# Transformer block with indexed latent attention, gated spatial mixing and routed experts

A Trainium2 kernel in raw Bass, and a series of changes to it. Each change is traced through the code, then its result is given.

The kernel runs in phases: `mixers` computes the latent attention and the spatial gating, `routing` picks `TK = 4` of 32 experts for each token, `experts` runs the expert layers, and `combine` adds the four result rows of each token. Within a phase every engine has its own program, and only semaphores order one engine against another. In `experts` a loop `Fori(1, NE)` on each engine overlaps the gather, the two products and the scatter of neighbouring experts, with single buffers such as `xg`, `y`, `row_in` and `row_out`. Weights arrive in the units of `ring`, and the products use the eight PSUM banks. Loads count 16 on their semaphore, and a compute instruction that signals counts 1.

## The inputs

The reference program's inputs, by name, type and shape:

~~~text
x: float32 [1, 512, 1024]
norm1_g: float32 [1024]
w_in: float32 [1024, 3524]
q_lat_g: float32 [256]
w_uq: float32 [256, 8, 128]
q_norm_g: float32 [128]
kv_norm_g: float32 [128]
w_uv: float32 [8, 128, 64]
w_q_idx: float32 [256, 4, 64]
k_idx_g: float32 [64]
gmlp_v_g: float32 [128]
w_spatial: float32 [4, 128, 128]
b_spatial: float32 [4, 128]
w_proj_a: float32 [512, 1024]
w_proj_b: float32 [512, 1024]
w_out: float32 [1024, 1024]
norm2_g: float32 [1024]
w_router: float32 [1024, 32]
b_router: float32 [32]
w_exp1: float32 [32, 1024, 2048]
b_exp1: float32 [32, 2048]
w_exp2: float32 [32, 1024, 1024]
b_exp2: float32 [32, 1024]
~~~

## The kernel

This version passes the check below. Parts that the changes do not touch are left out, as marked.

~~~python
from contextlib import ExitStack
import concourse.bass as bass
from concourse import mybir
P = 128
D = 1024
S = 512
NT = S // P
KD = D // P
G = 4
H = 8
QR = 256
KVR = 128
HV = 64
IH = 4
ID = 64
TOPK = 128
NE = 32
TK = 4
DE = 1024
LIMIT = 7.0
ALPHA = 1.702
EPS = 1e-6
OFF_U, OFF_V, OFF_LAT = 0, 512, 1024
LAT = QR + KVR + ID + IH
C_KV, C_KI, C_WI = QR, QR + KVR, QR + KVR + ID
OFF_GATE = OFF_LAT + LAT
NEG = -1.0e30
TAKEN = -3.0e38
TAKEN_BELOW = -2.0e38
BIG = 4096.0
UNITS = 12
UW = 2048
NEP = NE + 2
OVER = 15
# ... lines 35 to 38 left out
ALU = mybir.AluOpType
ACT = mybir.ActivationFunctionType
AX = mybir.AxisListType
# ... lines 42 to 49 left out
    def enter(self, turns, per_turn):
        self.first, self.per_turn, self.past = self.n, per_turn, turns * per_turn
# ... lines 52 to 55 left out
def build(nc, x, norm1_g, w_in, q_lat_g, w_uq, q_norm_g, kv_norm_g, w_uv, w_q_idx, k_idx_g,
          gmlp_v_g, w_spatial, b_spatial, w_proj_a, w_proj_b, w_out, norm2_g,
          w_router, b_router, w_exp1, b_exp1, w_exp2, b_exp2, out):
    xn2_rows = nc.dram_tensor("xn2_rows", (S, D), F32, kind="Internal").ap()
    pair_rows = nc.dram_tensor("pair_rows", (S * TK, D), F32, kind="Internal").ap()
    x_rows = x.rearrange("a (t p) d -> p (a t) d", p=P)
    out_rows = out.rearrange("a (t p) d -> p (a t) d", p=P)
    with ExitStack() as whole:
        def keep(name, shape, dt=F32):
            return whole.enter_context(nc.sbuf_tensor(name, shape, dt))
        def sem(name):
            return whole.enter_context(nc.semaphore(name))
        banks = [whole.enter_context(nc.psum_tensor(f"bank{i}", [P, 512], F32)) for i in range(8)]
# ... lines 69 to 78 left out
        def w1_src(e, k):
            return w_exp1[e, k * P:(k + 1) * P, :]
        def w2_src(e, q):
            return w_exp2[e, 2 * q * P:2 * (q + 1) * P, :].rearrange("(k p) n -> p k n", p=P)
        def unit_dst(j):
            return ring[:, j, :] if j < 8 else ring[:, j, :].rearrange("p (k n) -> p k n", k=2)
# ... lines 85 to 100 left out
def mixers(nc, sem, banks, ring, x_sb, ident, ones, cols, wr_sb, br_sb, w_landed, col_of,
# ... lines 102 to 105 left out
    with ExitStack() as ctx:
        def sb(name, shape, dt=F32):
            return ctx.enter_context(nc.sbuf_tensor(name, shape, dt))
# ... lines 109 to 199 left out
        QBLOCKS = [3, 2, 1]
        HALVES = [(b, g) for b in range(NT) for g in range(2)]
        PT_BEFORE = [sum(b + 1 for b, _ in HALVES[:i]) for i in range(len(HALVES) + 1)]
        MV = 16
# ... lines 204 to 220 left out
        def _(sp):
# ... lines 222 to 229 left out
            sp.dma_start(kvg[:, :], kv_norm_g.rearrange("(a p) -> a p", a=1).to_broadcast([P, KVR])
                         ).then_inc(first_loaded, 16)
            sp.dma_start(wqi, w_q_idx.rearrange("(k p) h d -> p k (h d)", p=P)).then_inc(qw_loaded, 16)
            sp.dma_start(wuq, w_uq.rearrange("(k p) h d -> p k (h d)", p=P)).then_inc(qw_loaded, 16)
            sp.dma_start(wsp, w_spatial.rearrange("g t s -> t g s")).then_inc(first_loaded, 16)
            sp.dma_start(w_v, in_cols(OFF_V, 512)).then_inc(v_w_loaded, 16)
            sp.dma_start(w_u, in_cols(OFF_U, 512)).then_inc(u_w_loaded, 16)
            sp.dma_start(bspat[:, :, :].rearrange("p g t -> p (g t)"),
                         b_spatial.rearrange("(a g) t -> a (g t)", a=1).to_broadcast([P, G * P])
                         ).then_inc(small_loaded, 16)
            sp.dma_start(br_sb[:, :], b_router.rearrange("(a n) -> a n", a=1).to_broadcast([P, NE])
                         ).then_inc(small_loaded, 16)
            sp.dma_start(wr_sb[:, :, :], w_router.rearrange("(k p) n -> p k n", p=P)).then_inc(small_loaded, 16)
            sp.wait_ge(wuv_zeroed, 1)
            for h in range(H):
                sp.dma_start(wuv[:, h, HV * (h % 2):HV * (h % 2) + HV], w_uv[h]).then_inc(small_loaded, 16)
            for i in range(4):
                if i == 1:
# ... lines 248 to 274 left out
            for j in (10, 11):
                sp.dma_start(unit_dst(j), w2_src(0, j - 8)).then_inc(w_landed[j], 16)
            sp.wait_ge(pb_ready, KD)
            for j in (8, 9):
                sp.dma_start(unit_dst(j), w2_src(0, j - 8)).then_inc(w_landed[j], 16)
            sp.wait_ge(x2_ready, 2 * NT)
            for j in (0, 1, 2, 3):
                sp.dma_start(unit_dst(j), w1_src(0, j)).then_inc(w_landed[j], 16)
            sp.wait_ge(x_again, 16 * NT)
            sp.wait_ge(small_loaded, 16 * 11)
        @block.gpsimd
        def _(pool):
            pool.memset(vecs[:, :], 0.0).then_inc(vecs_zeroed, 1)
            pool.memset(ident[:, :], 0.0).then_inc(consts_set, 1)
            pool.memset(ones[:, :], 1.0).then_inc(consts_set, 1)
            pool.wait_ge(consts_set, 2)
            pool.affine_select(out=ident[:, :], in_=ident[:, :], compare_op=ALU.not_equal, fill=1.0, base=0,
                               pattern=[[-1, P]], channel_multiplier=1).then_inc(consts_set, 1)
            pool.wait_ge(first_loaded, 16 * 2)
            pool.affine_select(out=wsp, in_=wsp, compare_op=ALU.is_ge, fill=0.0, base=0,
                               pattern=[[0, G], [-1, P]], channel_multiplier=1).then_inc(masked, 1)
            pool.wait_ge(xT_ready, 2 * NT)
            pool.memset(mask[:, 0, 0:P], 0.0).then_inc(masked, 1)
            pool.wait_ge(masked, 2)
            pool.affine_select(out=mask[:, 0, 0:P], in_=mask[:, 0, 0:P], compare_op=ALU.is_ge, fill=NEG,
                               base=0, pattern=[[-1, P]], channel_multiplier=1).then_inc(masked, 1)
            for n, b in enumerate(QBLOCKS):
                pool.wait_ge(score_done, n + 1)
                diag = mask[:, b, b * P:(b + 1) * P]
                pool.affine_select(out=diag, in_=diag, compare_op=ALU.is_ge, fill=NEG,
                                   base=0, pattern=[[-1, P]], channel_multiplier=1).then_inc(masked, 1)
            for i, (b, g) in enumerate(HALVES):
                n = (b + 1) * P
                for h in range(4):
                    hh = 4 * g + h
                    pool.wait_ge(inv_set, i + 1)
                    pool.tensor_scalar(probs[i % 2][:, h, 0:n], probs[i % 2][:, h, 0:n], den[:, b, hh:hh + 1], None,
                                       ALU.mult).then_inc(p_scaled, 1)
        @block.scalar
        def _(act):
            def step(ins):
                ins.then_inc(act_step, 1)
            for t in range(NT):
                act.wait_ge(x_loaded, 16 * NT)
                act.activation(gaT[:, 2 * t:2 * t + 2, :].rearrange("p a b -> p (a b)"), x_sb[:, t, :], ACT.Square,
                               accum_out=ss[:, 12 + t:13 + t]).then_inc(x_squared, 1)
            act.wait_ge(x_root, 1)
# ... lines 322 to 326 left out
            for t in range(NT):
                for j, (a, n) in enumerate(((0, QR), (C_KV, KVR), (C_KI, ID))):
                    act.activation(gaT[:, t, a:a + n], lat_sb[:, t, a:a + n], ACT.Square,
                                   accum_out=ss[:, 4 * j + t:4 * j + t + 1]).then_inc(lat_squared, 1)
            act.wait_ge(lat_mean, 3)
            act.activation(ss[:, 0:12], ss[:, 0:12], ACT.Sqrt).then_inc(lat_root, 1)
# ... lines 333 to 342 left out
            for h in range(H):
# ... lines 344 to 346 left out
                if h >= 2:
                    act.wait_ge(qss_ready, h - 1)
                act.activation(qsq[:, h % 2, :], banks[4 + h % 4][:, :], ACT.Square).then_inc(q_squared, 1)
            act.wait_ge(qss_ready, H)
            act.activation(ss[:, 16:48], banks[0][:, 0:NT * H], ACT.Copy).then_inc(qss_copied, 1)
            act.wait_ge(q_mean, 1)
            act.activation(mx[:, :, :].rearrange("p t h -> p (t h)"), den[:, :, :].rearrange("p t h -> p (t h)"),
                           ACT.Sqrt).then_inc(q_root, 1)
            for t in range(NT):
                act.wait_ge(v_ready, t + 1)
                act.activation(v_sb[:, t, :], banks[4 + t][:, :], ACT.Gelu_apprx_tanh).then_inc(v_gelu, 1)
            for g in range(G):
                act.wait_ge(u_ready, g + 1)
                act.activation(uT[:, g, :], banks[g][:, :], ACT.Gelu_apprx_tanh).then_inc(u_gelu, 1)
            act.wait_ge(v_gelu, NT)
            act.wait_ge(q_scale_set, 1)
            act.wait_ge(lat_squared, 3 * NT)
            for t in range(NT):
                for g in range(G):
                    act.activation(gaT[:, t, g * P:(g + 1) * P], v_sb[:, t, g * P:(g + 1) * P], ACT.Square,
                                   accum_out=ss[:, 16 + 4 * t + g:17 + 4 * t + g]).then_inc(v_squared, 1)
            act.wait_ge(v_mean, 1)
            act.activation(ss[:, 16:32], ss[:, 16:32], ACT.Sqrt).then_inc(v_root, 1)
            for i in range(16):
                act.wait_ge(gate_ready, i + 1)
                if i == 0:
                    act.wait_ge(v_squared, NT * G)
                if i == 12:
                    act.wait_ge(score_done, 3)
                dst = gaT[:, i, :] if i < 8 else gbT[:, i - 8, :]
                act.activation(dst, banks[(4 + i) % 8][:, :], ACT.Sigmoid).then_inc(gate_taken, 1)
            for i, (b, g) in enumerate(HALVES):
# ... lines 379 to 389 left out
                act.wait_ge(yb_ready, j + 1)
                if j == 0:
                    act.wait_ge(pa_ready, KD)
                act.activation(ybT[:, j, :], banks[j][:, :], ACT.Copy).then_inc(yb_taken, 1)
        @block.vector
        def _(dve):
            step = Steps(dve, dve_step)
            def mean(dst, src, n, signal):
                dve.tensor_scalar(dst, src, 1.0 / n, EPS, ALU.mult, ALU.add).then_inc(signal, 1)
            dve.memset(wuv[:, :, :], 0.0).then_inc(wuv_zeroed, 1)
            dve.wait_ge(x_squared, NT)
            mean(ss[:, 12:16], ss[:, 12:16], D, x_root)
            dve.wait_ge(x_root, 2)
            step(dve.reciprocal(ss[:, 12:16], ss[:, 12:16]))
            for t in range(NT):
                dve.tensor_scalar(x_sb[:, t, :], x_sb[:, t, :], ss[:, 12 + t:13 + t], None, ALU.mult
                                  ).then_inc(x_scaled, 1)
            dve.wait_ge(colsT_ready, 1)
            dve.tensor_copy(cols[:, :], banks[7][:, 0:21]).then_inc(cols_set, 1)
# ... lines 409 to 413 left out
                                  banks[j % 4][:, :].rearrange("p (k q) -> p k q", k=4),
                                  cols[:, N1 + 4 * half:N1 + 4 * half + 4].unsqueeze(2).to_broadcast([P, 4, P]),
                                  ALU.mult).then_inc(xT_taken, 1)
            step(dve.tensor_scalar(cols[:, QN:QN + 1], cols[:, QN:QN + 1], KVR ** -0.5, None, ALU.mult))
            dve.wait_ge(lat_squared, 3 * NT)
            for j, n in enumerate((QR, KVR, ID)):
                mean(ss[:, 4 * j:4 * j + 4], ss[:, 4 * j:4 * j + 4], n, lat_mean)
            dve.wait_ge(lat_root, 1)
            step(dve.reciprocal(ss[:, 0:12], ss[:, 0:12]))
            dve.wait_ge(first_loaded, 16 * 2)
            for t in range(NT):
                dve.tensor_scalar(lat_sb[:, t, 0:QR], lat_sb[:, t, 0:QR], ss[:, t:t + 1], None, ALU.mult
                                  ).then_inc(lat_scaled, 1)
            for t in range(NT):
                dve.scalar_tensor_tensor(kv[:, t, :], lat_sb[:, t, C_KV:C_KV + KVR], ss[:, 4 + t:5 + t], kvg[:, :],
                                         ALU.mult, ALU.mult).then_inc(lat_scaled, 1)
            for t in range(NT):
                dve.tensor_scalar(lat_sb[:, t, C_KI:C_KI + ID], lat_sb[:, t, C_KI:C_KI + ID], ss[:, 8 + t:9 + t],
                                  None, ALU.mult).then_inc(lat_scaled, 1)
# ... lines 433 to 442 left out
            for n, b in enumerate(QBLOCKS):
                w = (b + 1) * P
                for h in range(IH):
# ... lines 446 to 449 left out
                    else:
                        ins = dve.scalar_tensor_tensor(acc, relu[:, h, 0:w], widx[:, b, h:h + 1], acc,
                                                       ALU.mult, ALU.add)
                        if h < IH - 1:
                            step(ins)
# ... lines 455 to 470 left out
                dve.tensor_scalar(work, work, TAKEN_BELOW, NEG, ALU.is_gt, ALU.mult).then_inc(mask_set, 1)
            dve.wait_ge(v_squared, NT * G)
            mean(ss[:, 16:32], ss[:, 16:32], P, v_mean)
            dve.wait_ge(v_root, 1)
            step(dve.reciprocal(ss[:, 16:32], ss[:, 16:32]))
            for t in range(NT):
                vt = v_sb[:, t, :].rearrange("p (g n) -> p g n", g=G)
                dve.tensor_tensor(vt, vt, ss[:, 16 + 4 * t:20 + 4 * t].unsqueeze(2).to_broadcast([P, G, P]),
                                  ALU.mult).then_inc(v_scaled, 1)
            dve.wait_ge(small_loaded, 16 * 11)
            dve.wait_ge(u_gelu, G)
            for g in range(G):
                dve.wait_ge(mix_ready, g + 1)
                mixed = banks[4 + g][:, :].rearrange("p (t n) -> p t n", t=NT)
                step(dve.scalar_tensor_tensor(mixed, mixed, cols[:, VG:VG + 1],
                                              bspat[:, g:g + 1, :].to_broadcast([P, NT, P]), ALU.mult, ALU.add))
                dve.tensor_tensor(uT[:, g, :], uT[:, g, :], banks[4 + g][:, :], ALU.mult).then_inc(ya_set, 1)
            for c in range(KD):
                dve.wait_ge(pa_ready, c + 1)
                dve.wait_ge(gate_taken, 16)
                dve.tensor_tensor(gaT[:, c, :], gaT[:, c, :], banks[c][:, :], ALU.mult).then_inc(pa_taken, 1)
            dve.wait_ge(mask_set, 3)
            dve.wait_ge(masked, 6)
            for i, (b, g) in enumerate(HALVES):
# ... lines 495 to 497 left out
                for h in range(4):
                    hh = 4 * g + h
                    dve.wait_ge(s_ready, 4 * i + h + 1)
                    dve.tensor_tensor_reduce(probs[i % 2][:, h, 0:n], banks[h][:, 0:n], mask[:, b, 0:n], 1.0, TAKEN,
                                             ALU.add, ALU.max, mx[:, b, hh:hh + 1]).then_inc(s_masked, 1)
                dve.wait_ge(s_masked, 4 * i + 4)
                dve.scalar_tensor_tensor(mx[:, b, 4 * g:4 * g + 4], mx[:, b, 4 * g:4 * g + 4], -1.0,
# ... lines 505 to 508 left out
            for c in range(KD):
                dve.wait_ge(pb_ready, c + 1)
                step(dve.tensor_tensor(gbT[:, c, :], gbT[:, c, :], banks[4 + c % 4][:, :], ALU.mult))
                dve.tensor_tensor(gaT[:, c, :], gaT[:, c, :], gbT[:, c, :], ALU.add).then_inc(merged, 1)
            for j in range(2 * NT):
                t, n = j // 2, j % 2
                dve.wait_ge(x2_ready, j + 1)
                dve.wait_ge(x_again, 16 * NT)
                dve.tensor_tensor(x_sb[:, t, 512 * n:512 * n + 512], x_sb[:, t, 512 * n:512 * n + 512],
                                  banks[j % 4][:, :], ALU.add).then_inc(x2_taken, 1)
            dve.wait_ge(x2_taken, 2 * NT)
        @block.tensor
        def _(pe):
# ... lines 522 to 618 left out
            for g in range(G):
                pe.wait_ge(gate_taken, 9 + g)
                pe.wait_ge(v_scaled, NT)
                for t in range(NT):
                    last = pe.matmul(banks[4 + g][:, t * P:(t + 1) * P], v_sb[:, t, g * P:(g + 1) * P], wsT[:, g, :],
                                     start=True, stop=True)
                last.then_inc(mix_ready, 1)
# ... lines 626 to 655 left out
                for kt in range(b + 1):
                    pe.wait_ge(pT_taken, PT_BEFORE[i] + kt + 1)
                    last = pe.matmul(banks[6 + g][:, :], kv[:, kt, :], pT[:, kt, :], start=(kt == 0), stop=(kt == b))
                last.then_inc(o_ready, 1)
            for i in range(len(HALVES)):
                scores(i)
                if i >= 1:
                    mix_values(i - 1)
            mix_values(len(HALVES) - 1)
            pe.wait_ge(small_loaded, 16 * 11)
            for j in range(4):
                pe.wait_ge(s_masked, NT * H)
                pe.wait_ge(o_taken, len(HALVES))
                product(banks[j][:, :], [(wuv[:, 2 * j + a, :], oT[:, 2 * j + a, :]) for a in range(2)]
                        ).then_inc(yb_ready, 1)
            pe.wait_ge(pb_loaded, 16)
            pe.wait_ge(yb_taken, 4)
            for c in range(KD):
                if c >= 4:
# ... lines 675 to 679 left out
            for j in range(2 * NT):
                t, n = j // 2, j % 2
                if j >= 4:
                    pe.wait_ge(x2_taken, j - 3)
                product(banks[j % 4][:, :], [(gaT[:, k, t * P:(t + 1) * P], wout[:, k, 512 * n:512 * n + 512])
                                             for k in range(KD)]).then_inc(x2_ready, 1)
def routing(nc, sem, banks, x_sb, ident, ones, cols, N2, wr_sb, br_sb, tab, rk, bias, eq, slot_iota,
            counts, over_flag, xn2_rows, b_exp1, b_exp2):
    with ExitStack() as ctx:
        def sb(name, shape, dt=F32):
            return ctx.enter_context(nc.sbuf_tensor(name, shape, dt))
# ... lines 691 to 717 left out
        def _(sp):
            for part in range(3):
                sp.dma_start(bfull[32 * part:32 * part + 32, 0:2 * DE], b_exp1).then_inc(bias_loaded, 16)
                sp.dma_start(bfull[32 * part:32 * part + 32, 2 * DE:2 * DE + D], b_exp2).then_inc(bias_loaded, 16)
            rows = xn2_rows.rearrange("(t p) d -> p t d", p=P)
            for t in range(NT):
                sp.wait_ge(r_scaled, t + 1)
                sp.dma_start(rows[:, t, :], xs[:, t, :]).then_inc(rows_stored, 16)
            sp.wait_ge(rows_stored, 16 * NT)
        @block.gpsimd
        def _(pool):
            pool.iota(e_iota[:, :], pattern=[[1, NE]], base=0, channel_multiplier=0,
                      allow_small_or_imprecise_dtypes=True).then_inc(r_consts, 1)
            pool.iota(slot_iota[:, :], pattern=[[1, P]], base=0, channel_multiplier=0,
                      allow_small_or_imprecise_dtypes=True).then_inc(r_consts, 1)
            pool.iota(token[:, :], pattern=[[P, NT]], base=-int(BIG), channel_multiplier=1,
                      allow_small_or_imprecise_dtypes=True).then_inc(r_consts, 1)
            pool.iota(pair_row[:, :], pattern=[[TK * P, NT]], base=-int(BIG), channel_multiplier=TK,
                      allow_small_or_imprecise_dtypes=True).then_inc(r_consts, 1)
            pool.memset(before[:, :], 1.0).then_inc(r_consts, 1)
            pool.memset(eq[:, :], 0.0).then_inc(r_consts, 1)
            pool.memset(tab[:, :, :, :], 0.0).then_inc(r_consts, 1)
            pool.memset(rk[:, :, :], -1.0).then_inc(r_consts, 1)
            pool.wait_ge(r_consts, 8)
            pool.affine_select(out=before[:, :], in_=before[:, :], compare_op=ALU.is_gt, fill=0.0, base=0,
                               pattern=[[1, P]], channel_multiplier=-1).then_inc(r_consts, 1)
            for part in range(3):
                pool.wait_ge(r_consts, 9 + part)
                pool.affine_select(out=eq[:, :], in_=eq[:, :], compare_op=ALU.not_equal, fill=1.0, base=-32 * part,
                                   pattern=[[-1, NEP]], channel_multiplier=1).then_inc(r_consts, 1)
        @block.scalar
        def _(act):
            for t in range(NT):
                act.activation(xs[:, t, :], x_sb[:, t, :], ACT.Square, accum_out=r_ss[:, t:t + 1]).then_inc(r_squared, 1)
            act.wait_ge(r_root, 1)
            act.activation(r_ss[:, :], r_ss[:, :], ACT.Sqrt).then_inc(r_root, 1)
            for t in range(NT):
                act.wait_ge(top_set, t + 1)
                act.activation(gate[:, t, :], top[:, t, 0:TK], ACT.Exp, bias=negmax[:, t:t + 1],
                               accum_out=gsum[:, t:t + 1]).then_inc(exp_set, 1)
        @block.vector
        def _(dve):
            step = Steps(dve, r_step)
            dve.wait_ge(r_squared, NT)
            dve.tensor_scalar(r_ss[:, :], r_ss[:, :], 1.0 / D, EPS, ALU.mult, ALU.add).then_inc(r_root, 1)
            dve.wait_ge(r_root, 2)
            step(dve.reciprocal(r_ss[:, :], r_ss[:, :]))
            for t in range(NT):
                dve.tensor_scalar(xs[:, t, :], x_sb[:, t, :], r_ss[:, t:t + 1], None, ALU.mult).then_inc(r_scaled, 1)
            for j in range(2 * NT):
                t, half = j // 2, j % 2
                dve.wait_ge(r_T_ready, j + 1)
                dve.tensor_tensor(xn2T[:, 4 * half:4 * half + 4, t * P:(t + 1) * P],
                                  banks[4 + j % 2][:, :].rearrange("p (k q) -> p k q", k=4),
                                  cols[:, N2 + 4 * half:N2 + 4 * half + 4].unsqueeze(2).to_broadcast([P, 4, P]),
                                  ALU.mult).then_inc(r_T_taken, 1)
            dve.wait_ge(r_consts, 12)
            for t in range(NT):
                dve.wait_ge(route_ready, t + 1)
                step(dve.tensor_tensor(logits[:, t, :], banks[t][:, 0:NE], br_sb[:, :], ALU.add))
                step(dve.max(top[:, t, :], logits[:, t, :]))
                dve.tensor_scalar(negmax[:, t:t + 1], top[:, t, 0:1], -1.0, None, ALU.mult).then_inc(top_set, 1)
                step(dve.max_index(top_at[:, t, :], top[:, t, :], logits[:, t, :]))
                step(dve.tensor_copy(top_col[:, t, :], top_at[:, t, :]))
                for k in range(TK):
                    ins = dve.tensor_scalar(hot[:, t, k, :], e_iota[:, :], top_col[:, t, k:k + 1], None, ALU.is_equal)
                step(ins)
                ins = dve.tensor_reduce(routed[:, t, :], hot[:, t, :, :].rearrange("p k e -> p e k"), AX.X, ALU.add)
                ins.then_inc(routed_set, 1)
            for t in range(NT):
                dve.wait_ge(exp_set, t + 1)
                step(dve.reciprocal(gsum[:, t:t + 1], gsum[:, t:t + 1]))
                step(dve.tensor_scalar(gate[:, t, :], gate[:, t, :], gsum[:, t:t + 1], None, ALU.mult))
                dve.wait_ge(routed_set, t + 1)
                dve.tensor_scalar(tab[:, t, 0, 0:NE], routed[:, t, :], token[:, t:t + 1], None, ALU.mult)
                step(dve.tensor_scalar(tab[:, t, 1, 0:NE], routed[:, t, :], pair_row[:, t:t + 1], None, ALU.mult))
                step(dve.tensor_scalar(tab[:, t, 2, 0:NE], hot[:, t, 0, :], gate[:, t, 0:1], None, ALU.mult))
                for k in range(1, TK):
                    dve.scalar_tensor_tensor(tab[:, t, 1, 0:NE], hot[:, t, k, :], float(k), tab[:, t, 1, 0:NE],
                                             ALU.mult, ALU.add)
                    step(dve.scalar_tensor_tensor(tab[:, t, 2, 0:NE], hot[:, t, k, :], gate[:, t, k:k + 1],
                                                  tab[:, t, 2, 0:NE], ALU.mult, ALU.add))
            for t in range(NT):
                dve.wait_ge(rank_ready, t + 1)
                step(dve.scalar_tensor_tensor(rk[:, t, 0:NE], banks[4 + t][:, 0:NE], 1.0, routed[:, t, :],
                                              ALU.add, ALU.mult))
                step(dve.tensor_scalar(rk[:, t, 0:NE], rk[:, t, 0:NE], -1.0, None, ALU.add))
            dve.wait_ge(count_ready, 1)
            step(dve.tensor_copy(counts[:, :], banks[0][:, 64:64 + NE]))
            step(dve.tensor_reduce(over_f[:, :], counts[:, :], AX.X, ALU.max))
            step(dve.tensor_scalar(over_flag[:, :], over_f[:, :], float(P), None, ALU.is_gt))
            dve.wait_ge(bias_loaded, 16 * 6)
            step(dve.tensor_copy(bias[:, :], bfull[:, :]))
            for part in (1, 2):
                rows = slice(32 * part, 96)
                for r in range(part, 3):
                    rows = slice(32 * r, 32 * r + 32)
                    step(dve.tensor_tensor(bfull[rows, :], bfull[rows, :], bias[rows, :], ALU.subtract))
                    step(dve.tensor_copy(bias[rows, :], bfull[rows, :]))
        @block.tensor
        def _(pe):
            for j in range(2 * NT):
                t, half = j // 2, j % 2
                pe.wait_ge(r_scaled, t + 1)
                if j >= 2:
                    pe.wait_ge(r_T_taken, j - 1)
                for k in range(4):
                    last = pe.transpose(banks[4 + j % 2][:, k * P:(k + 1) * P],
                                        xs[:, t, (4 * half + k) * P:(4 * half + k + 1) * P], ident[:, :])
                last.then_inc(r_T_ready, 1)
            for t in range(NT):
                pe.wait_ge(r_T_taken, 2 * t + 2)
                for k in range(KD):
                    last = pe.matmul(banks[t][:, 0:NE], xn2T[:, k, t * P:(t + 1) * P], wr_sb[:, k, :],
                                     start=(k == 0), stop=(k == KD - 1))
                last.then_inc(route_ready, 1)
            pe.wait_ge(r_consts, 12)
            pe.wait_ge(r_T_taken, 2 * NT)
            for t in range(NT):
                pe.wait_ge(routed_set, t + 1)
                for s in range(t + 1):
                    last = pe.matmul(banks[4 + t][:, 0:NE], before[:, :] if s == t else ones[:, :], routed[:, s, :],
                                     start=(s == 0), stop=(s == t))
                last.then_inc(rank_ready, 1)
            for t in range(NT):
                last = pe.matmul(banks[0][:, 64:64 + NE], ones[:, :], routed[:, t, :], start=(t == 0),
                                 stop=(t == NT - 1))
            last.then_inc(count_ready, 1)
def experts(nc, sem, banks, ring, ident, n2col, tab, rk, bias, eq, slot_iota, counts, over_flag,
            w_landed, unit_dst, xn2_rows, pair_rows, w_exp1, w_exp2):
    with ExitStack() as ctx:
        def sb(name, shape, dt=F32):
            return ctx.enter_context(nc.sbuf_tensor(name, shape, dt))
# ... lines 851 to 857 left out
        xg = sb("xg", [P, D])
        xgT = sb("xgT", [P, KD, P])
        hg = sb("hg", [P, DE])
        hu = sb("hu", [P, DE])
        sg = sb("sg", [P, DE])
        act_sb = sb("act_sb", [P, DE])
        actT = sb("actT", [P, KD, P])
        y = sb("y", [P, D])
        onesb = sb("onesb", [96, P], BF16)
        zero = sb("zero", [P, 1])
        carried = sb("carried", [P, 2])
        def w1_rows(e, k):
            return w_exp1[bass.ds(e, 1), k * P:(k + 1) * P, :].rearrange("a p n -> (a p) n")
        def w2_rows(e, q):
            return w_exp2[bass.ds(e, 1), 2 * q * P:2 * (q + 1) * P, :].rearrange("a (k p) n -> p (a k) n", p=P)
        def gather(pool):
            return pool.indirect_dma_start(out=xg[:, :], out_offset=None, in_=xn2_rows,
                                           in_offset=bass.IndirectOffsetOnAxis(ap=row_in[:, 0:1], axis=0),
                                           bounds_check=S - 1, oob_is_err=False)
        def carry_waits(pool, i, signal):
            pool.tensor_tensor(carried[:, i:i + 1], zero[:, :], zero[:, :], ALU.add).then_inc(signal, 1)
        def scatter(pool):
            return pool.indirect_dma_start(out=pair_rows,
                                           out_offset=bass.IndirectOffsetOnAxis(ap=row_out[:, 0:1], axis=0),
                                           in_=y[:, :], in_offset=None, bounds_check=S * TK - 1, oob_is_err=False)
        e_consts = sem("e_consts")
        gather_carried, scatter_carried = sem("gather_carried"), sem("scatter_carried")
        pick_set, slots_ready, slots_taken = sem("pick_set"), sem("slots_ready"), sem("slots_taken")
        gathered, scattered = sem("gathered"), sem("scattered")
        xT_ready, xT_taken = sem("xgT_ready"), sem("xgT_taken")
        selh_set, sely_set = sem("selh_set"), sem("sely_set")
        w1_used, w2_used = sem("w1_used"), sem("w2_used")
        h_ready, hg_set, hu_set, hgu_set = sem("h_ready"), sem("hg_set"), sem("hu_set"), sem("hgu_set")
        sig_done, act_set = sem("sig_done"), sem("act_set")
        aT_ready, aT_taken = sem("aT_ready"), sem("aT_taken")
        y_ready, y_set, row_out_set = sem("y_ready"), sem("y_set"), sem("row_out_set")
        block = ctx.enter_context(nc.Block())
        @block.sync
        def _(sp):
            with sp.Fori(1, NE) as e:
                for k in range(KD):
                    if k < KD - 1:
                        sp.wait_ge(w1_used, e * 7 + (k - 6))
                    else:
                        sp.wait_ge(h_ready, e)
                    sp.dma_start(unit_dst(k), w1_rows(e, k)).then_inc(w_landed[k], 16)
                for q in range(4):
                    if q < 3:
                        sp.wait_ge(w2_used, e * 3 + (q - 2))
                    else:
                        sp.wait_ge(y_ready, e)
                    sp.dma_start(unit_dst(8 + q), w2_rows(e, q)).then_inc(w_landed[8 + q], 16)
        @block.gpsimd
        def _(pool):
            pool.memset(xg[:, :], 0.0).then_inc(e_consts, 1)
            pool.memset(onesb[:, :], 1.0).then_inc(e_consts, 1)
            pool.memset(zero[:, :], 0.0).then_inc(e_consts, 1)
            pool.wait_ge(e_consts, 3)
            for e in range(3):
                pool.wait_ge(slots_taken, e + 1)
                if e:
                    pool.wait_ge(xT_ready, 2 * e)
                gather(pool).then_inc(gathered, 16)
            with pool.Fori(1, NE) as e:
                pool.wait_ge(slots_taken, e + 3)
                pool.wait_ge(xT_ready, e * 2 + 4)
                carry_waits(pool, 0, gather_carried)
                gather(pool).then_inc(gathered, 16)
                pool.wait_ge(row_out_set, e)
                pool.wait_ge(y_set, e * 2)
                carry_waits(pool, 1, scatter_carried)
                scatter(pool).then_inc(scattered, 16)
            pool.wait_ge(row_out_set, NE)
            pool.wait_ge(y_set, 2 * NE)
            scatter(pool).then_inc(scattered, 16)
            pool.wait_ge(gathered, 16 * NEP)
            pool.wait_ge(scattered, 16 * NE)
        @block.scalar
        def _(act):
            def sigmoid(e):
                act.wait_ge(hg_set, e * 2 + 2)
                act.activation(sg[:, :], hg[:, :], ACT.Sigmoid, scale=ALPHA).then_inc(sig_done, 1)
            def copy_activations(e):
                for half in range(2):
                    act.wait_ge(aT_ready, e * 2 + (half + 1))
                    act.activation(actT[:, 4 * half:4 * half + 4, :].rearrange("p k q -> p (k q)"),
                                   banks[6 + half][:, :], ACT.Copy).then_inc(aT_taken, 1)
            def gated_rows(e):
                for n in range(2):
                    act.activation(y[:, 512 * n:512 * n + 512], banks[4 + n][:, :], ACT.Copy,
                                   scale=gates[:, bass.ds(e, 1)]).then_inc(y_set, 1)
            sigmoid(0)
            copy_activations(0)
            with act.Fori(1, NE) as e:
                act.wait_ge(act_set, e)
                sigmoid(e)
                act.wait_ge(y_ready, e)
                act.wait_ge(slots_taken, e + 2)
                with_rows = e * 16 - 16
                act.wait_ge(scattered, with_rows)
                gated_rows(e - 1)
                copy_activations(e)
            act.wait_ge(y_ready, NE)
            act.wait_ge(scattered, 16 * (NE - 1))
            gated_rows(NE - 1)
        @block.vector
        def _(dve):
            def pick_tokens(e):
                for t in range(NT):
# ... lines 967 to 969 left out
            def take_slots(e):
                dve.tensor_scalar(dest[:, bass.ds(e, 1)], banks[7][:, 1:2], BIG, None, ALU.add)
                dve.tensor_copy(gates[:, bass.ds(e, 1)], banks[7][:, 2:3])
                dve.tensor_scalar(row_in[:, :], banks[7][:, 0:1], BIG, None, ALU.add).then_inc(slots_taken, 1)
            def take_tokens(e):
                for half in range(2):
                    dve.wait_ge(xT_ready, e * 2 + (half + 1))
                    dve.tensor_tensor(xgT[:, 4 * half:4 * half + 4, :],
                                      banks[6 + half][:, :].rearrange("p (k q) -> p k q", k=4),
                                      n2col[:, 4 * half:4 * half + 4].unsqueeze(2).to_broadcast([P, 4, P]), ALU.mult
                                      ).then_inc(xT_taken, 1)
            def select(sel, e, signal):
                dve.tensor_scalar(sel[:, :], onesb[:, :], eq[:, bass.ds(e, 1)], None, ALU.mult).then_inc(signal, 1)
            def clip(e):
                dve.wait_ge(h_ready, e + 1)
# ... lines 985 to 990 left out
                dve.wait_ge(hu_set, e * 2 + 2)
                dve.scalar_tensor_tensor(hu[:, :], hu[:, :], 1.0, hg[:, :], ALU.add, ALU.mult).then_inc(hgu_set, 1)
            def activate(e):
                dve.wait_ge(hgu_set, e + 1)
                dve.wait_ge(sig_done, e + 1)
                dve.tensor_tensor(act_sb[:, :], hu[:, :], sg[:, :], ALU.mult).then_inc(act_set, 1)
            dve.wait_ge(e_consts, 2)
            select(sel_h, 0, selh_set)
            select(sel_y, 0, sely_set)
# ... lines 1000 to 1014 left out
            take_tokens(1)
            dve.tensor_copy(row_out[:, :], dest[:, 0:1]).then_inc(row_out_set, 1)
            with dve.Fori(1, NE) as e:
                pick_tokens(e + 2)
                clip(e)
                dve.wait_ge(gathered, e * 16 + 32)
                dve.wait_ge(slots_ready, e + 3)
                take_slots(e + 2)
                dve.wait_ge(aT_ready, e * 2)
                activate(e)
                select(sel_h, e + 1, selh_set)
                take_tokens(e + 1)
                dve.wait_ge(y_ready, e)
                select(sel_y, e, sely_set)
                dve.wait_ge(gather_carried, e)
                dve.wait_ge(scatter_carried, e)
                dve.wait_ge(scattered, e * 16)
                dve.tensor_copy(row_out[:, :], dest[:, bass.ds(e, 1)]).then_inc(row_out_set, 1)
        @block.tensor
        def _(pe):
            def slots(e):
                pe.wait_ge(pick_set, e + 1)
                for t in range(NT):
                    last = pe.matmul(banks[7][:, 0:3], pick[:, t, :],
                                     tab[:, t, :, bass.ds(e, 1)].rearrange("p a b -> p (a b)"),
                                     start=(t == 0), stop=(t == NT - 1))
                last.then_inc(slots_ready, 1)
            def transpose_half(src, half, signal):
                for k in range(4):
                    last = pe.transpose(banks[6 + half][:, k * P:(k + 1) * P],
                                        src[:, (4 * half + k) * P:(4 * half + k + 1) * P], ident[:, :])
                last.then_inc(signal, 1)
            def products_h(e):
                pe.wait_ge(selh_set, e + 1)
# ... lines 1049 to 1057 left out
            def products_y(e, ks):
                for k in ks:
                    if k == 0:
                        pe.wait_ge(sely_set, e + 1)
                        for n in range(2):
                            pe.matmul(banks[4 + n][:, :], sel_y[:, :],
                                      bias[:, 2 * DE + 512 * n:2 * DE + 512 * n + 512], start=True, stop=False)
                        pe.wait_ge(aT_taken, e * 2 + 2)
                    if k % 2 == 0:
                        pe.wait_ge(w_landed[8 + k // 2], e * 16 + 16)
                    for n in range(2):
                        last = pe.matmul(banks[4 + n][:, :], actT[:, k, :],
                                         ring[:, 8 + k // 2, 1024 * (k % 2) + 512 * n:1024 * (k % 2) + 512 * n + 512],
                                         start=False, stop=(k == KD - 1))
                    if k == KD - 1:
                        last.then_inc(y_ready, 1)
                    elif k % 2 == 1:
                        last.then_inc(w2_used, 1)
# ... lines 1076 to 1090 left out
            for half in range(2):
                transpose_half(act_sb, half, aT_ready)
            with pe.Fori(1, NE) as e:
                pe.wait_ge(hu_set, e * 2)
                products_h(e)
                pe.wait_ge(aT_taken, e * 2)
                slots(e + 2)
                pe.wait_ge(gathered, e * 16 + 32)
                transpose_half(xg, 0, xT_ready)
                pe.wait_ge(y_set, e * 2 - 2)
                products_y(e - 1, range(0, 4))
                pe.wait_ge(slots_taken, e + 3)
                transpose_half(xg, 1, xT_ready)
                products_y(e - 1, range(4, KD))
                pe.wait_ge(act_set, e + 1)
                pe.wait_ge(xT_taken, e * 2 + 4)
                for half in range(2):
                    transpose_half(act_sb, half, aT_ready)
            pe.wait_ge(y_set, 2 * NE - 2)
            products_y(NE - 1, range(KD))
def combine(nc, sem, ring, x_sb, pair_rows, out_rows):
    pairs_loaded = [sem(f"pairs_loaded{t}") for t in range(NT)]
    halves_summed, rows_summed, x_summed, out_stored = (sem("halves_summed"), sem("rows_summed"), sem("x_summed"),
                                                        sem("out_stored"))
    src = pair_rows.rearrange("(t p k) d -> t p (k d)", p=P, k=TK)
    part = [ring[:, 2 * t:2 * t + 2, :].rearrange("p a n -> p (a n)") for t in range(NT)]
    with nc.Block() as block:
        @block.sync
        def _(sp):
            for t in range(NT):
                sp.dma_start(part[t], src[t]).then_inc(pairs_loaded[t], 16)
            for t in range(NT):
                sp.wait_ge(x_summed, t + 1)
                sp.dma_start(out_rows[:, t, :], x_sb[:, t, :]).then_inc(out_stored, 16)
            sp.wait_ge(out_stored, 16 * NT)
        @block.vector
        def _(dve):
            for t in range(NT):
                dve.wait_ge(pairs_loaded[t], 16)
                p = part[t]
                dve.tensor_tensor(p[:, 0:2 * D], p[:, 0:2 * D], p[:, 2 * D:4 * D], ALU.add).then_inc(halves_summed, 1)
                dve.wait_ge(halves_summed, t + 1)
                dve.tensor_tensor(p[:, 0:D], p[:, 0:D], p[:, D:2 * D], ALU.add).then_inc(rows_summed, 1)
                dve.wait_ge(rows_summed, t + 1)
                dve.tensor_tensor(x_sb[:, t, :], x_sb[:, t, :], p[:, 0:D], ALU.add).then_inc(x_summed, 1)
_INS = ['x', 'norm1_g', 'w_in', 'q_lat_g', 'w_uq', 'q_norm_g', 'kv_norm_g', 'w_uv', 'w_q_idx', 'k_idx_g',
        'gmlp_v_g', 'w_spatial', 'b_spatial', 'w_proj_a', 'w_proj_b', 'w_out', 'norm2_g',
        'w_router', 'b_router', 'w_exp1', 'b_exp1', 'w_exp2', 'b_exp2']
def kernel(**inputs):
# ... lines 1140 to 1144 left out
    for name in _INS:
        a = np.ascontiguousarray(inputs[name])
        arrays[f"in_{name}"] = a
        args.append(nc.dram_tensor(f"in_{name}", a.shape, mybir.dt.from_np(a.dtype), kind="ExternalInput").ap())
    shape = inputs["x"].shape
    args.append(nc.dram_tensor("out_y", shape, F32, kind="ExternalOutput").ap())
# ... lines 1151 to 1154 left out
~~~

## The check

Each version is built for the chip and then run in the instruction-level simulator with its race detector on. The run must end, and the outputs must be finite and agree with the reference within bounds. A version can fail by a data race (a PSUM bank conflict among them), a semaphore race, a deadlock, NaN or inf, wrong values, a read of memory that it has not written, or a refusal by the build. The simulator fills memory that was never written with NaN and refuses most reads of bytes that still belong to an earlier tile.

## Change 1, to the kernel above

~~~diff
--- before.py
+++ after.py
@@ -477,7 +477,7 @@
                 vt = v_sb[:, t, :].rearrange("p (g n) -> p g n", g=G)
                 dve.tensor_tensor(vt, vt, ss[:, 16 + 4 * t:20 + 4 * t].unsqueeze(2).to_broadcast([P, G, P]),
                                   ALU.mult).then_inc(v_scaled, 1)
-            dve.wait_ge(small_loaded, 16 * 11)
+            dve.wait_ge(small_loaded, 16 * 13)
             dve.wait_ge(u_gelu, G)
             for g in range(G):
                 dve.wait_ge(mix_ready, g + 1)
@@ -662,7 +662,7 @@
                 if i >= 1:
                     mix_values(i - 1)
             mix_values(len(HALVES) - 1)
-            pe.wait_ge(small_loaded, 16 * 11)
+            pe.wait_ge(small_loaded, 16 * 13)
             for j in range(4):
                 pe.wait_ge(s_masked, NT * H)
                 pe.wait_ge(o_taken, len(HALVES))
@@ -953,8 +953,7 @@
                 sigmoid(e)
                 act.wait_ge(y_ready, e)
                 act.wait_ge(slots_taken, e + 2)
-                with_rows = e * 16 - 16
-                act.wait_ge(scattered, with_rows)
+                act.wait_ge(row_out_set, e)
                 gated_rows(e - 1)
                 copy_activations(e)
             act.wait_ge(y_ready, NE)
@@ -1097,7 +1096,7 @@
                 slots(e + 2)
                 pe.wait_ge(gathered, e * 16 + 32)
                 transpose_half(xg, 0, xT_ready)
-                pe.wait_ge(y_set, e * 2 - 2)
+                pe.wait_ge(row_out_set, e)
                 products_y(e - 1, range(0, 4))
                 pe.wait_ge(slots_taken, e + 3)
                 transpose_half(xg, 1, xT_ready)
~~~

The change raises the `small_loaded` waits of the vector and tensor engines from `16 * 11` to `16 * 13`, and replaces the expert loop's `scattered` wait on the scalar engine and `y_set` wait on the tensor engine with `row_out_set` at `e`. Two things are to be checked: whether `small_loaded` reaches `16 * 13`, and whether `row_out_set` at `e` implies the `scattered` count that protects `y`.

On the sync queue `small_loaded` is raised by the loads of `bspat`, `br_sb` and `wr_sb` and by eight loads of `wuv`, one for each of the `H = 8` heads. Eleven loads of 16 give 176, while `16 * 13` is 208. The queue's own last wait still asks for `16 * 11`.

The vector engine therefore stands for good at `dve.wait_ge(small_loaded, 16 * 13)`. The increments of `ya_set`, `pa_taken`, `s_masked`, `merged` and `x2_taken` all lie behind that line, so `ya_set` stays at 0 instead of 4. The tensor engine has the same wait for 208 ahead of its `yb_ready` and `x2_ready` products, so `sp.wait_ge(x2_ready, 2 * NT)` cannot be met either. No load is left that would add to `small_loaded`, so neither wait is ever met.

In the expert loop the vector engine's turn e - 1 raises `row_out_set` to e behind `scattered` at 16(e - 1), which equals `with_rows`. That place holds, but the loop is never reached.

Verdict: it deadlocks.

Result: the version deadlocked.

~~~text
DeadlockException: Deadlock detected!
simulate(): machine quiescent with 65 timeline(s) still parked — deadlock:
  core 0 I-103: parked on SemWait { wait: SyncWait { sync_type: semaphore, id: 174, ant_name: Some("pa_ready"), wait_mode: sem_ge_imm, wait_value: Some(8), wait_reg: None }, receive_overhead_ns: 0 }
  core 0 I-1511: parked on DeviceAcquire { device: Engine { engine: PE, component: WAIT_STAGE }, role: OTHER, parts: DeviceParts { mask: 65535, mode: 0 } }
  core 0 I-1511: parked on SemWait { wait: SyncWait { sync_type: semaphore, id: 173, ant_name: Some("ya_set"), wait_mode: sem_ge_imm, wait_value: Some(4), wait_reg: None }, receive_overhead_ns: 29 }
  core 0 I-1512: parked on DeviceAcquire { device: Engine { engine: PE, component: WAIT_STAGE }, role: OTHER, parts: DeviceParts { mask: 65535, mode: 0 } }
[cut]
~~~

## Change 2, to the kernel above

~~~diff
--- before.py
+++ after.py
@@ -281,7 +281,7 @@
             for j in (0, 1, 2, 3):
                 sp.dma_start(unit_dst(j), w1_src(0, j)).then_inc(w_landed[j], 16)
             sp.wait_ge(x_again, 16 * NT)
-            sp.wait_ge(small_loaded, 16 * 11)
+            sp.wait_ge(small_loaded, 16 * 13)
         @block.gpsimd
         def _(pool):
             pool.memset(vecs[:, :], 0.0).then_inc(vecs_zeroed, 1)
@@ -290,7 +290,7 @@
             pool.wait_ge(consts_set, 2)
             pool.affine_select(out=ident[:, :], in_=ident[:, :], compare_op=ALU.not_equal, fill=1.0, base=0,
                                pattern=[[-1, P]], channel_multiplier=1).then_inc(consts_set, 1)
-            pool.wait_ge(first_loaded, 16 * 2)
+            pool.wait_ge(small_loaded, 16 * 2)
             pool.affine_select(out=wsp, in_=wsp, compare_op=ALU.is_ge, fill=0.0, base=0,
                                pattern=[[0, G], [-1, P]], channel_multiplier=1).then_inc(masked, 1)
             pool.wait_ge(xT_ready, 2 * NT)
@@ -953,8 +953,7 @@
                 sigmoid(e)
                 act.wait_ge(y_ready, e)
                 act.wait_ge(slots_taken, e + 2)
-                with_rows = e * 16 - 16
-                act.wait_ge(scattered, with_rows)
+                act.wait_ge(row_out_set, e)
                 gated_rows(e - 1)
                 copy_activations(e)
             act.wait_ge(y_ready, NE)
@@ -1097,7 +1096,7 @@
                 slots(e + 2)
                 pe.wait_ge(gathered, e * 16 + 32)
                 transpose_half(xg, 0, xT_ready)
-                pe.wait_ge(y_set, e * 2 - 2)
+                pe.wait_ge(row_out_set, e)
                 products_y(e - 1, range(0, 4))
                 pe.wait_ge(slots_taken, e + 3)
                 transpose_half(xg, 1, xT_ready)
~~~

The change raises the sync queue's last `small_loaded` wait to `16 * 13`, makes `pool` await `small_loaded` instead of `first_loaded` before masking `wsp`, and uses `row_out_set` for two expert-loop waits. Two things are to be checked: whether `small_loaded` at `16 * 2` implies that the load of `wsp` has landed, and whether the increments of `small_loaded` add up to `16 * 13`.

The load of `wsp` signals `first_loaded`, together with that of `kvg`. `small_loaded` belongs to other loads: `bspat`, `br_sb` and `wr_sb`, issued after `wsp`, and eight of `wuv`, issued once the vector engine's first memset has set `wuv_zeroed`. No line holds any of these eleven until `pool` has passed its wait, so 32 of 176 increments can come from different loads. The wait is a semaphore race.

It does not order `wsp` either. The Trainium skill (DMA: Bandwidth & Descriptors) says that completion is not FIFO per issuing engine. On a chip `wsp` can still be landing while `affine_select` masks it in place.

Eleven loads of 16 give 176, and the sync queue's last wait asks for 208, which is a second fault, a deadlock. That wait stands behind `x2_ready`. The tensor engine issues those products after awaiting `s_masked`, the vector engine signals `s_masked` after `dve.wait_ge(masked, 6)`, and the mask of `wsp` gives the first of these six. The wait on `pool` is thus met first.

Verdict: it fails with a semaphore race.

Result: the version failed with a semaphore race.

~~~text
SemaphoreRace: Pool (I-134) waits for semaphore $117 small_loaded >= 32, which can be met by SP (I-70) (incremented it to 16), SP (I-71) (incremented it to 32) and also by SP (I-80) (incremented it to 160), SP (I-81) (incremented it to 176): on hardware the wait may pass after either.
~~~

## Change 3, to the kernel above

~~~diff
--- before.py
+++ after.py
@@ -953,8 +953,7 @@
                 sigmoid(e)
                 act.wait_ge(y_ready, e)
                 act.wait_ge(slots_taken, e + 2)
-                with_rows = e * 16 - 16
-                act.wait_ge(scattered, with_rows)
+                act.wait_ge(row_out_set, e)
                 gated_rows(e - 1)
                 copy_activations(e)
             act.wait_ge(y_ready, NE)
@@ -1097,7 +1096,7 @@
                 slots(e + 2)
                 pe.wait_ge(gathered, e * 16 + 32)
                 transpose_half(xg, 0, xT_ready)
-                pe.wait_ge(y_set, e * 2 - 2)
+                pe.wait_ge(row_out_set, e)
                 products_y(e - 1, range(0, 4))
                 pe.wait_ge(slots_taken, e + 3)
                 transpose_half(xg, 1, xT_ready)
~~~

In the expert loop, the scalar engine's wait on `scattered` before `gated_rows` and the tensor engine's wait on `y_set` before `products_y` both become waits for `row_out_set` to reach `e`. Two things are to be checked: whether `row_out_set` at `e` implies that the scatters have finished reading `y`, and whether it implies that `gated_rows` has finished reading `banks[4]` and `banks[5]`.

`row_out_set` becomes 1 with the copy of `dest[:, 0:1]` ahead of the loop, and the vector engine's turn e raises it to e + 1 behind `dve.wait_ge(scattered, e * 16)`. The value e, from 2 on, therefore comes from turn e - 1, behind `scattered` at 16(e - 1), which is the old `with_rows`. `pool` issues each scatter only after `row_out_set` at its own turn, so one scatter is in flight at a time and 16(e - 1) means e - 1 whole scatters. `y` is free. At e = 1 nothing has read it.

`gated_rows(e - 2)` brings `y_set` to 2e - 2 in the scalar engine's turn e - 1. `pool` awaits that number in its turn e - 1 before the scatter that completes 16(e - 1). So `row_out_set` at e includes the old `y_set` count, and `banks[4]` and `banks[5]` have been read.

No circle arises: the vector engine's turn e - 1 needs `y_ready` at e - 1, `xT_ready` at 2e + 2, `sig_done` at e and `y_set` at 2e - 2, all supplied in turn e - 1 of their engines.

Verdict: it passes the check.

Result: the version passed the check.
